# A change to a kernel

A Trainium2 kernel in raw Bass. Each change is traced through the code before it is run; then its result is given, and at the end why.

## The inputs

From the reference program:

~~~python
D_MODEL = 1024
BATCH = 1
SEQ = 512
DEPTH = 1
D_POOL = D_MODEL // 2
POOL_WINDOWS = (2, 4, 8, 16)
POOL_GROUP = D_POOL // len(POOL_WINDOWS)
D_GLA_V = D_MODEL // 2
GLA_HEADS = 4
GLA_DK = (D_GLA_V // 2) // GLA_HEADS
GLA_DV = D_GLA_V // GLA_HEADS
GLA_RANK = 16
GATE_NORM = 16.0
GLA_CHUNK = 64
D_IN = D_POOL + 2 * GLA_HEADS * GLA_DK + 2 * D_GLA_V + 2 * GLA_RANK
N_EXPERTS = 32
N_GROUPS = 4
EXPERTS_PER_GROUP = N_EXPERTS // N_GROUPS
TOP_K = 2
D_FF = 512
MOE_BLOCK = 512
EPS = 1e-6
kernel_name = "hybrid_pool_gla_groupmoe_adaln_encoder"
_drawn_inputs = setup_inputs
def setup_inputs(seed: int = 0) -> dict:
    key = jax.random.key(seed)
    ks = jax.random.split(key, 20)
    f32 = jnp.float32
    nrm = lambda k, shape, scale: jax.random.normal(k, shape, f32) * scale
    L, D = DEPTH, D_MODEL
    return {
        "x": nrm(ks[0], (BATCH, SEQ, D), 1.0),
        "c": nrm(ks[1], (BATCH, D), 1.0),
        "w_mod": nrm(ks[2], (L, D, 6 * D), 0.5 * D ** -0.5),
        "b_mod": nrm(ks[3], (L, 6 * D), 0.02),
        "w_in": nrm(ks[4], (L, D, D_IN), D ** -0.5),
        "w_pool": nrm(ks[5], (L, len(POOL_WINDOWS), POOL_GROUP, POOL_GROUP), POOL_GROUP ** -0.5),
        "pool_scale": 1.0 + nrm(ks[6], (L, D_POOL), 0.02),
        "w_gk_up": nrm(ks[7], (L, 2, GLA_RANK, GLA_HEADS * GLA_DK), GLA_RANK ** -0.5),
        "b_gk": nrm(ks[8], (L, 2, GLA_HEADS * GLA_DK), 0.1),
        "gla_norm_g": 1.0 + nrm(ks[9], (L, GLA_DV), 0.02),
        "w_out": nrm(ks[10], (L, D, D), D ** -0.5),
        "w_router": nrm(ks[11], (D, N_EXPERTS), D ** -0.5),
        "b_router": nrm(ks[12], (N_EXPERTS,), 0.01),
        "w1": nrm(ks[13], (L, N_EXPERTS, D, D_FF), D ** -0.5),
        "w3": nrm(ks[14], (L, N_EXPERTS, D, D_FF), D ** -0.5),
        "w2": nrm(ks[15], (L, N_EXPERTS, D_FF, D), D_FF ** -0.5),
        "final_g": 1.0 + nrm(ks[16], (D,), 0.02),
    }
def setup_inputs(seed=0):
    import zlib
    import numpy as np
    out = dict(_drawn_inputs(seed))
    spreads = {}
    factors = {'pool_scale': 5.452, 'b_gk': 4.255, 'gla_norm_g': 4.331, 'final_g': 2.869}
    for name, (base, spread) in spreads.items():
        noise = np.random.default_rng([zlib.crc32(name.encode()), seed]).standard_normal(out[name].shape)
        drawn = base * np.exp(spread * noise) if base else spread * noise
        out[name] = __import__('jax').numpy.asarray(drawn.astype(out[name].dtype))
    for name, factor in factors.items():
        out[name] = (out[name] * factor).astype(out[name].dtype)
    return out
~~~

## The kernel

This version passes the check below. Parts that the changes do not touch are left out, as marked.

~~~python
from contextlib import ExitStack
import numpy as np
import concourse.bass as bass
# ... lines 4 to 9 stand in the diff
AX_X = mybir.AxisListType.X
P = 128
D = 1024
S = 512
KD = D // P
NT = S // P
DG = 512
WINDOWS = (2, 4, 8, 16)
HEADS, DK, DV = 4, 64, 128
# ... lines 19 to 22 left out
E_N, G_N, EPG = 32, 4, 8
# ... lines 24 to 29 left out
UNIT = 4096
SLOTS = 8
# ... lines 32 to 37 left out
EXTRA_AHEAD = EXTRA_STEPS - EXTRA_UP + 1
A_AHEAD = Y_AHEAD = 2
SC = dict(c=(0, 8), bmod=(8, 24), pscale=(24, 28), bgk=(28, 32), ng=(32, 33), eps=(33, 34))
# ... lines 41 to 48 stand in the diff
    out, at, ed = [], 0, 0
    for w in WINDOWS:
        out.append((at, w // 2, ed))
        at += S + w - 1
# ... lines 53 to 55 left out
def constants():
    r = np.arange(P)
    cp = np.zeros((P, CP_N), np.float32)
    cp[:, 0:128] = np.eye(P)
    cp[:, 128:192] = np.arange(CAP)[None]
    cp[:, 192:200] = -CAP * np.arange(ROUNDS)[None]
    ct = np.zeros((P, CT_N), np.float32)
    ct[:, 0:512] = (np.arange(S) % CHUNK != 0)[None]
# ... lines 64 to 69 stand in the diff
    cm[:, 128:256] = same & (r[:, None] > r[None, :])
    ce = np.zeros((P, EDGE_N), np.float32)
    t = np.arange(S)
    for w, (_, _, ed) in zip(WINDOWS, POOL_AT):
        cnt = np.minimum(t - w // 2 + w - 1, S - 1) - np.maximum(t - w // 2, 0) + 1
# ... lines 75 to 79 left out
JOBS = ([f"mr{i}" for i in range(4)] + ["mcol"] + [f"xT{k}" for k in range(KD)]
        + [f"u{i}" for i in range(4)] + ["r", "q0", "q1", "k0", "k1"] + [f"gk{i}" for i in range(4)]
        + [f"v{i}" for i in range(4)] + [f"yp{i}" for i in range(4)] + [f"g{i}" for i in range(4)]
        + [f"m{a}{i + j}" for i in (4, 6) for a in "rb" for j in range(2)]
        + [f"att{d}{h}" for d in range(2) for h in range(HEADS)]
        + [f"kdt{d}{p}" for d in range(2) for p in range(2)]
# ... lines 86 to 94 stand in the diff
SU = {n: i for i, n in enumerate(STREAM)}
PRE_UNITS = len(STREAM)
SPLIT = ["u", "qk", "v", "g", "wo0", "wo1"]
DEPTH = 4
LAST_JOB = ["u3", "k1", "v3", "g3", "wo03", "wo13"]
OUT_SCALAR = ([f"mr{i}" for i in range(4)] + [f"xT{k}" for k in range(KD)]
              + [f"u{i}" for i in range(4)] + ["r", "q0", "q1", "k0", "k1"] + [f"gk{i}" for i in range(4)]
# ... lines 102 to 113 stand in the diff
def build(nc, A, out, g2_row, x1_row):
    ctx = ExitStack()
    with ctx:
        def sb(name, shape, dt=F32):
            return ctx.enter_context(nc.sbuf_tensor(name, shape, dt))
        def sem(name):
            return ctx.enter_context(nc.semaphore(name))
        first = (nc.sbuf_base + 63) // 64 * 64
        total = SLOTS * UNIT + 4 * UNIT + 3 * D + 960
        def place(name, at, shape, dt=F32):
# ... lines 124 to 130 stand in the diff
        YA = SLOTS * UNIT + 4 * UNIT
        ring = place("ring", 0, [P, SLOTS, UNIT])
        x1 = place("x1", X1, [P, NT, D])
        mid = place("mid", MID, [P, UNIT])
        low = place("low", LOW, [P, UNIT])
# ... lines 136 to 139 left out
        cat_hi = [place("pool_hi", MID + 2048, [P, 4, S], F32R), place("gla_hi", BIG, [P, 4, S], F32R)]
        cat_lo = [place("pool_lo", 5 * UNIT, [P, 4, S], F32R), place("gla_lo", 6 * UNIT, [P, 4, S], F32R)]
# ... lines 142 to 147 left out
        spread = place("spread", YA, [P, 3 * D])
# ... lines 149 to 152 left out
        extra_rows = place("extra_rows", YA, [P, D])
        y_lo = place("y_lo", YA + D, [P, D], F32R)
        slot_tok = place("slot_tok", YA + 2 * D, [P, 2, S], F32R)
        onehot_t = place("onehot", LOW, [P, NT, P], F32R)
        after = place("after", 4 * UNIT, [P, 2 * UNIT])
# ... lines 158 to 163 stand in the diff
            assert at[0] <= 960
            return keep[:, at[0] - n:at[0]]
        cp = take(CP_N)
        ident, iota, offs = cp[:, 0:128], cp[:, 128:192], cp[:, 192:200]
        cols = take(SC_N)
        col = {n: cols[:, a:b] for n, (a, b) in SC.items()}
        wrt = take(KD * E_N).rearrange("p (k e) -> p k e", k=KD)
# ... lines 171 to 176 left out
        count_i = take(PAIRS).bitcast(I32)
        modc = take(16)
        cs = take(KD)
        ssq = take(NT)
        rstd = take(NT)
# ... lines 182 to 188 stand in the diff
        v_s = scr[:, 2048:4096].rearrange("p (t c) -> p t c", t=NT)
        g_s = scr[:, 4096:6144].rearrange("p (h t) -> p h t", h=HEADS)
        up = scr[:, 4096:4096 + POOL_N]
# ... lines 192 to 202 stand in the diff
        rt_s, rt_sel, rt_a, rt_tmp = (rt[:, i * 128:(i + 1) * 128].rearrange("p (t e) -> p t e", t=NT) for i in range(4))
        rt_srt = rt[:, 512:640].rearrange("p (t g e) -> p t g e", t=NT, g=G_N)
        rt_gs, rt_goh = (rt[:, 640 + i * 16:656 + i * 16].rearrange("p (t g) -> p t g", t=NT) for i in range(2))
        rt_in, rt_oh1, rt_oh2 = (scr[:, 1024 + i * 32:1056 + i * 32].rearrange("p (t e) -> p t e", t=NT) for i in range(3))
# ... lines 207 to 210 left out
        acc = mid[:, :].rearrange("p (t n) -> p t n", t=NT)
# ... lines 212 to 219 left out
        cat = low[:, :].rearrange("p (k t) -> p k t", k=KD)
# ... lines 221 to 225 left out
        h2t = low[:, :].rearrange("p (k t) -> p k t", k=KD)
# ... lines 227 to 234 left out
        bank = [ctx.enter_context(nc.psum_tensor(f"bank{i}", [P, 512], F32)) for i in range(8)]
        def sems(names):
            return [sem(n) for n in names.split()]
        landed = [sem(f"landed{i}") for i in range(SLOTS)]
        x_in = [sem(f"x_in{t}") for t in range(NT)]
        cols_in, ident_in, keep_in, tmp_in, small_in, wr_in, bias_in = sems(
            "cols_in ident_in keep_in tmp_in small_in wr_in bias_in")
        job_done, out_scalar, out_vector = sems("job_done out_scalar out_vector")
        vector_chain, pool_chain = sems("vector_chain pool_chain")
        cs_ready, cb_ready, ssq_ready, std_ready, xn_ready = sems("cs_ready cb_ready ssq_ready std_ready xn_ready")
        h_parts, wr_parts, w_hi_ready, w_lo_ready, chunk_used = sems("h_parts wr_parts w_hi_ready w_lo_ready chunk_used")
        cat_hi_ready, cat_lo_ready, h2_hi_ready, h2_lo_ready, x1_saved = sems(
# ... lines 247 to 254 stand in the diff
        a_done, sil_ready, hid_ready, t_done, hidt_ready = sems(
# ... lines 256 to 261 stand in the diff
        w_mod, w_in, w_out = A["w_mod"][0], A["w_in"][0], A["w_out"][0]
        def rows(w):
            return w.rearrange("(k p) n -> p k n", p=P)
# ... lines 265 to 278 left out
        tail_x = ring[:, s0, :].rearrange("p (t n) -> p t n", t=NT)
        tail_g2, tail_fg = ring[:, s0 + 1, 0:D], ring[:, s0 + 1, D:2 * D]
# ... lines 281 to 294 left out
        def used_up(eng, n):
# ... lines 296 to 300 left out
            else:
                eng.wait_ge(job_done, JOB["mr" + name[1:]] + 1)
        @block.sync
        def _(sp):
# ... lines 305 to 320 left out
            for n in range(SLOTS):
                if n < PRE_SLOTS:
                    used_up(sp, [m for m in range(PRE_UNITS) if m % PRE_SLOTS == n][-1])
                elif n == PRE_SLOTS:
                    sp.wait_ge(job_done, JOB["wo13"] + 1)
                    sp.wait_ge(g2_saved, 16)
                elif n == 6:
                    sp.wait_ge(routed, 1)
                    sp.wait_ge(job_done, len(JOBS))
                    sp.wait_ge(out_vector, len(OUT_VECTOR))
# ... lines 331 to 355 left out
            sp.dma_start(tail_g2, g2_row.to_broadcast([P, D])).then_inc(tail_in, 16)
            sp.dma_start(tail_x, x1_row.rearrange("(t p) n -> p t n", p=P)).then_inc(tail_in, 16)
            sp.dma_start(tail_fg, A["final_g"].rearrange("(a n) -> a n", a=1).to_broadcast([P, D])).then_inc(tail_in, 16)
            out_r = out[0].rearrange("(t p) n -> p t n", p=P)
            for t in range(NT):
                sp.wait_ge(fin, t + 1)
                sp.dma_start(out_r[:, t, :], acc[:, t, :]).then_inc(stored, 16)
            sp.wait_ge(stored, 16 * NT)
        def full(eng, name):
            eng.wait_ge(job_done, JOB[name] + 1)
            return bank[JOB[name] % 8]
        def read_out(eng, name):
            if name in OUT_SCALAR:
                eng.wait_ge(out_scalar, OUT_SCALAR.index(name) + 1)
            else:
                eng.wait_ge(out_vector, OUT_VECTOR.index(name) + 1)
        @block.tensor
        def _(pe):
            mm = nc.tensor.matmul
            todo = iter(JOBS)
            def start(name):
                assert next(todo) == name, name
                j = JOB[name]
                if j >= 8:
                    read_out(pe, JOBS[j - 8])
                return bank[j % 8]
# ... lines 382 to 385 left out
            def mod_rows(i):
                b = start(f"mr{i}")
                w = slot_in(f"m{i}")
                for k in range(KD):
                    j = k % 4
                    last = mm(b[32 * j:32 * j + 32, :], cb[:, k, :], w[:, k, :], start=k < 4, stop=k >= 4,
                              tile_position=(0, 32 * j), skip_group_check=True)
                last.then_inc(job_done, 1)
# ... lines 394 to 401 left out
            last.then_inc(job_done, 1)
            for k in range(KD):
# ... lines 404 to 409 left out
                last.then_inc(job_done, 1)
# ... lines 411 to 415 left out
            def low_rank():
# ... lines 417 to 420 left out
                last.then_inc(job_done, 1)
            def product(unit_name, names, a_hi, a_lo, stationary_w, ready=None):
                banks = [start(n) for n in names]
                for k in range(KD):
                    c = KD * SPLIT.index(unit_name) + k
                    pe.wait_ge(w_hi_ready, c + 1)
                    pe.wait_ge(w_lo_ready, c + 1)
                    if ready is not None:
                        ready(k)
                    for i, b in enumerate(banks):
                        s_ = slice(i * P, (i + 1) * P)
                        if stationary_w:
                            last = three(b[:, :], a_hi[:, k, :], a_lo[:, k, :], w_hi[:, c % DEPTH, s_], w_lo[:, c % DEPTH, s_],
                                         k, k == KD - 1, True)
                        else:
                            ah, al = (a_hi[:, k], a_lo[:, k]) if unit_name[0] != "w" else (a_hi[k // 4][:, k % 4], a_lo[k // 4][:, k % 4])
                            last = three(b[:, :], ah[:, s_], al[:, s_], w_hi[:, c % DEPTH, :], w_lo[:, c % DEPTH, :],
                                         k, k == KD - 1, False)
                        if k == KD - 1:
                            last.then_inc(job_done, 1)
                    if k < KD - 1:
                        last.then_inc(chunk_used, 1)
# ... lines 443 to 466 left out
            for d in range(2):
                for pr in range(2):
                    b = [start(f"att{d}{2 * pr + hh}") for hh in range(2)]
                    pe.wait_ge(qe_ready, 2 * d + pr + 1)
                    for t in range(NT):
                        c = slice(t * P, (t + 1) * P)
                        for hh in range(2):
                            r = slice(hh * DK, (hh + 1) * DK)
                            last = mm(b[hh][:, c], ke[r, d, pr, c], qe[r, d, pr, c], start=True, stop=True)
                            if t == NT - 1:
                                last.then_inc(job_done, 1)
            for d in range(2):
                for pr in range(2):
# ... lines 480 to 484 left out
                    last.then_inc(job_done, 1)
            mod_pair(8)
            read_out(pe, "v3")
            for d in range(2):
                for pr in range(2):
                    read_out(pe, f"kdt{d}{pr}")
                    b = [start(f"upd{d}{pr}{par}") for par in range(2)]
                    for t in range(NT):
                        for hh in range(2):
                            for par in range(2):
# ... lines 495 to 499 left out
                                if t == NT - 1 and hh == 1:
                                    last.then_inc(job_done, 1)
            mod_pair(10)
            for pr in range(2):
# ... lines 504 to 506 left out
                for t in range(NT):
# ... lines 508 to 517 left out
                    for n, (d, ch, si) in enumerate(parts):
                        c = slice(ch * CHUNK, (ch + 1) * CHUNK)
                        for hh in range(2):
                            r = slice(hh * DK, (hh + 1) * DK)
# ... lines 522 to 555 stand in the diff
                    pe.wait_ge(h2_ready, t + 1)
                    for j in range(4):
                        k = 4 * hf + j
                        last = nc.tensor.transpose(b[:, j * P:(j + 1) * P], h2[:, t, k * P:(k + 1) * P], ident)
# ... lines 560 to 577 stand in the diff
            A1, A3, TB, Y0, Y1, G0, G1, CA = bank
            SUM_BANKS = (TB, CA, Y0, Y1)
            extra_n = pe.alloc_register("pe_extra_rounds")
# ... lines 581 to 729 left out
        def _(act):
# ... lines 731 to 750 left out
            def high_parts(c0, c1):
                for c in range(c0, c1):
                    n = SU[SPLIT[c // KD]]
                    if SPLIT[c // KD][0] == "w":
                        act.wait_ge(scaled, c - 4 * KD + 1)
                    elif c % KD == 0 or c == c0:
                        act.wait_ge(landed[n % PRE_SLOTS], 16 * (n // PRE_SLOTS + 1))
                    part_free(act, c)
                    nc.scalar.copy(w_hi[:, c % DEPTH, :], raw_chunk(c)).then_inc(w_hi_ready, 1)
            read_out(act, "mcol")
            for k in range(KD):
# ... lines 762 to 764 left out
                a(h_tmp[:, k % 2, :], b[:, :], ACT.Identity, bias=modc[:, k:k + 1], scale=modc[:, 8 + k:9 + k]).then_inc(out_scalar, 1)
# ... lines 766 to 769 left out
            for g in range(4):
                b = full(act, f"u{g}")
                o, left, _ = POOL_AT[g]
                nc.scalar.copy(up[:, o + left:o + left + S], b[:, :]).then_inc(out_scalar, 1)
            b = full(act, "r")
            nc.scalar.copy(r_t, b[0:2 * RANK, :]).then_inc(out_scalar, 1)
            high_parts(12, 20)
            for i, name in enumerate(("q0", "q1", "k0", "k1")):
                b = full(act, name)
                dst = (q_s, q_s, k_s, k_s)[i][:, i % 2, :]
                a(dst, b[:, :], ACT.Copy, scale=DK ** -0.5 if i < 2 else 1.0).then_inc(out_scalar, 1)
            for i in range(4):
                b = full(act, f"gk{i}")
                a(la[:, i // 2, i % 2, :], b[:, :], ACT.Identity, bias=col["bgk"][:, i:i + 1]).then_inc(out_scalar, 1)
# ... lines 784 to 788 left out
            for i in range(4):
                act.wait_ge(gate_exp, i + 1)
                a(bb[:, i // 2, i % 2, :], bb[:, i // 2, i % 2, :], ACT.Ln, bias=1.0).then_inc(softplus, 1)
            high_parts(24, 28)
            for g in range(4):
                b = full(act, f"yp{g}")
                a(cat[:, g, :], b[:, :], ACT.Copy, scale=col["pscale"][:, g:g + 1]).then_inc(out_scalar, 1)
            high_parts(28, 32)
            for h in range(HEADS):
                b = full(act, f"g{h}")
                a(g_s[:, h, :], b[:, :], ACT.Silu).then_inc(out_scalar, 1)
            act.wait_ge(b_ready, 4)
            def decays(i):
                d, pr = i // 2, i % 2
                a(qe[:, d, pr, :], bb[:, d, pr, :], ACT.Exp, scale=1.0 / GATE_NORM).then_inc(exp_ready, 1)
                a(ke[:, d, pr, :], bb[:, d, pr, :], ACT.Exp, scale=-1.0 / GATE_NORM).then_inc(exp_ready, 1)
                whole = bb[:, d, pr, :].rearrange("p (c n) -> p c n", n=CHUNK)[:, :, (CHUNK - 1) if d == 0 else 0]
                a(decay[:, i, :], whole, ACT.Exp, scale=1.0 / GATE_NORM).then_inc(exp_ready, 1)
            def mod_part(i):
                b = full(act, f"mr{i}")
                if i >= 6:
                    act.wait_ge(job_done, JOB[f"mb{i - 2}"] + 1)
# ... lines 811 to 818 stand in the diff
                    act.wait_ge(kd_ready, 4)
                nc.scalar.copy(kdtok[:, i // 2, i % 2, :, :].rearrange("p t c -> p (t c)"), b[:, :]).then_inc(out_scalar, 1)
            for i in range(8, 12):
                mod_part(i)
            def high_cat(k):
                nc.scalar.copy(cat_hi[k // 4][:, k % 4, :], cat[:, k, :]).then_inc(cat_hi_ready, 1)
            read_out(act, "yp3")
            act.wait_ge(job_done, JOB["upd111"] + 1)
            for k in range(4):
                high_cat(k)
            act.wait_ge(job_done, JOB["mb11"] + 1)
            act.wait_ge(g2_saved, 16)
# ... lines 831 to 856 stand in the diff
            A1, A3, TB, Y0, Y1, G0, G1, CA = bank
            extra_n = act.alloc_register("act_extra_rounds")
# ... lines 859 to 868 left out
            def gathered(q, buf, first=False):
# ... lines 870 to 873 left out
                nc.scalar.copy(slot_tok[:, buf, :], CA[:, :]).then_inc(pt_ready, 1)
                if not first:
                    act.wait_ge(yl_ready, 2 * q)
                nc.scalar.copy(w_slot[:, buf:buf + 1], A1[:, 0:1]).then_inc(w_ready, 1)
# ... lines 878 to 888 left out
            def pair(it, j, last_pair=False):
# ... lines 890 to 893 left out
                def extra_round(r):
# ... lines 895 to 900 left out
                    nc.scalar.copy(w_slot[:, nb:nb + 1], A1[:, 0:1]).then_inc(extra, 1)
# ... lines 902 to 907 left out
                    nc.scalar.copy(hid_t.rearrange("p k s -> p (k s)"), TB[:, :]).then_inc(extra, 1)
# ... lines 909 to 916 left out
                if last_pair:
                    act.wait_ge(c_done, 8 * p + 8)
                    for hf in range(2):
                        c = slice(hf * 512, (hf + 1) * 512)
                        act.wait_ge(end_ready, hf + 1)
                        nc.scalar.copy(y_hi[:, c], y_end[:, c]).then_inc(yh_ready, 1)
# ... lines 923 to 934 left out
            for t in range(NT):
                act.wait_ge(acc_done, 8 * PAIRS + 2 * t + 2)
                a(x1[:, t, :], acc[:, t, :], ACT.Square, accum_out=ssq[:, t:t + 1]).then_inc(fin_ssq, 1)
                act.wait_ge(fin_ssq, t + 1)
                a(rstd[:, t:t + 1], ssq[:, t:t + 1], ACT.Sqrt, bias=col["eps"], scale=1.0 / D).then_inc(fin_std, 1)
        @block.vector
        def _(dve):
            v = nc.vector
            n_chain = [0]
            def link(ins):
                n_chain[0] += 1
                ins.then_inc(vector_chain, 1)
                dve.wait_ge(vector_chain, n_chain[0])
            dve.wait_ge(cs_ready, 1)
            v.tensor_copy(cb, cs.unsqueeze(2).to_broadcast([P, KD, 32])).then_inc(cb_ready, 1)
            dve.wait_ge(std_ready, 1)
            link(v.reciprocal(rstd, rstd))
            for t in range(NT):
                v.tensor_scalar(xn[:, t, :], x1[:, t, :], rstd[:, t:t + 1], None, ALU.mult).then_inc(xn_ready, 1)
            b = full(dve, "mcol")
            link(v.tensor_tensor(modc, b[:, 0:16], col["bmod"], ALU.add))
            v.tensor_scalar(modc[:, 8:16], modc[:, 8:16], 1.0, None, ALU.add).then_inc(out_vector, 1)
            def low_weights(c0, c1):
                for c in range(c0, c1):
                    dve.wait_ge(w_hi_ready, c + 1)
                    v.tensor_tensor(w_lo[:, c % DEPTH, :], raw_chunk(c), w_hi[:, c % DEPTH, :].bitcast(F32),
                                    ALU.subtract).then_inc(w_lo_ready, 1)
# ... lines 962 to 972 left out
            low_weights(6, 20)
            for i in range(4):
                read_out(dve, f"gk{i}")
                y, t = la[:, i // 2, i % 2, :], bb[:, i // 2, i % 2, :]
# ... lines 977 to 982 stand in the diff
                link(v.scalar_tensor_tensor(y, y, 0.0, t, ALU.min, ALU.subtract))
                if i // 2 == 0:
                    ins = v.tensor_tensor_scan(t, reset, y, 0.0, ALU.mult, ALU.add)
                else:
                    ins = v.tensor_tensor_scan(t[:, ::-1], reset, y[:, ::-1], 0.0, ALU.mult, ALU.add)
                ins.then_inc(b_ready, 1)
            low_weights(24, 28)
            for t in range(NT):
                b = full(dve, f"v{t}")
                v.tensor_copy(v_s[:, t, :], b[:, :]).then_inc(out_vector, 1)
            low_weights(28, 32)
            read_out(dve, "k1")
            def decayed(i):
                d, pr = i // 2, i % 2
                dve.wait_ge(exp_ready, 3 * i + 3)
                v.tensor_tensor(qe[:, d, pr, :], qe[:, d, pr, :], q_s[:, pr, :], ALU.mult)
                v.tensor_tensor(ke[:, d, pr, :], ke[:, d, pr, :], k_s[:, pr, :], ALU.mult).then_inc(qe_ready, 1)
                dve.wait_ge(qe_ready, i + 1)
                v.tensor_tensor(kd[:, d, pr, :].rearrange("p (c n) -> p c n", n=CHUNK),
                                ke[:, d, pr, :].rearrange("p (c n) -> p c n", n=CHUNK),
                                decay[:, i, :].unsqueeze(2).to_broadcast([P, NCH, CHUNK]), ALU.mult).then_inc(kd_ready, 1)
            def mod_row(i):
                b = full(dve, f"mb{i}")
                c = slice((i % 2) * 512, (i % 2 + 1) * 512)
                bias = bias_b[:, (i - 4) * 512:(i - 3) * 512]
                if i < 10:
                    v.scalar_tensor_tensor((g1b, sh2b, sc2b)[(i - 4) // 2][:, c], b[:, :], 1.0 if i in (8, 9) else 0.0, bias,
# ... lines 1010 to 1022 stand in the diff
                for h in range(HEADS):
                    b = full(dve, f"att{d}{h}")
                    if d:
                        read_out(dve, f"att0{h}")
                    m = masks[:, d * P:(d + 1) * P].bitcast(I32).unsqueeze(1).to_broadcast([P, NT, P])
                    v.copy_predicated(att[:, h, :].rearrange("p (t i) -> p t i", t=NT), m,
                                      b[:, :].rearrange("p (t i) -> p t i", t=NT)).then_inc(out_vector, 1)
            mod_row(8)
            mod_row(9)
            for d in range(2):
                for pr in range(2):
# ... lines 1034 to 1039 left out
                    for i, n in enumerate(order):
# ... lines 1041 to 1043 left out
                        else:
                            s_in = st[d][:, pr, n - 1 if d == 0 else n, :]
                            ins = v.scalar_tensor_tensor(s_out, s_in, decay[:, 2 * d + pr, n:n + 1], upd(n), ALU.mult, ALU.add)
                        if i < NCH - 2:
                            link(ins)
                        else:
                            ins.then_inc(out_vector, 2)
            mod_row(10)
            mod_row(11)
            def low_cat(k):
                dve.wait_ge(cat_hi_ready, k + 1)
                v.tensor_tensor(cat_lo[k // 4][:, k % 4, :], cat[:, k, :], cat_hi[k // 4][:, k % 4, :].bitcast(F32),
                                ALU.subtract).then_inc(cat_lo_ready, 1)
            read_out(dve, "mb11")
# ... lines 1058 to 1075 stand in the diff
                return v.tensor_tensor(x1[:, t, c], x1[:, t, c], b[:, :], ALU.add).then_inc(out_vector, 1)
            for t in range(NT):
                residual(0, t)
            low_weights(44, 48)
            for t in range(NT):
                residual(1, t)
            for t in range(NT):
# ... lines 1083 to 1085 left out
                v.tensor_tensor(h2[:, t, :], h2[:, t, :], sh2b, ALU.add).then_inc(h2_ready, 1)
            dve.wait_ge(keep_in, 48)
            read_out(dve, "lg")
            gview = lambda z: z.rearrange("p t (g e) -> p t g e", g=G_N)
            big4 = [P, NT, G_N, EPG]
# ... lines 1091 to 1107 left out
            goh4 = rt_goh.unsqueeze(3).to_broadcast(big4)
            link(v.tensor_tensor(gview(rt_tmp), gview(rt_sel), goh4, ALU.mult))
            link(v.tensor_reduce(rt_in, gview(rt_tmp).rearrange("p t g e -> p t e g"), AX_X, ALU.add))
            link(v.tensor_tensor(rt_srt, rt_srt, goh4, ALU.mult))
            link(v.tensor_reduce(rt_t12, rt_srt[:, :, :, 0:2].rearrange("p t g e -> p t e g"), AX_X, ALU.add))
# ... lines 1113 to 1120 stand in the diff
            link(v.tensor_tensor(gwt[:, :, 0:E_N], gwt[:, :, 0:E_N], rt_m.unsqueeze(2).to_broadcast([P, NT, E_N]), ALU.mult))
            b = full(dve, "rk")
            v.scalar_tensor_tensor(rankm[:, :, 0:E_N], b[:, 0:NT * E_N].rearrange("p (t e) -> p t e", t=NT), 1.0, rt_a,
                                   ALU.add, ALU.mult).then_inc(out_vector, 1)
            read_out(dve, "rk")
# ... lines 1126 to 1129 left out
            v.tensor_reduce(count_f, b[:, 0:E_N].rearrange("p (a e) -> p a e", e=2), AX_X, ALU.max).then_inc(out_vector, 1)
            read_out(dve, "cnt")
            v.tensor_copy(count_i, count_f).then_inc(routed, 1)
# ... lines 1133 to 1137 left out
            def one_hot(q, off, cols_ready, cols_count):
                v.tensor_scalar(rank_pair, rankm[:, :, bass.ds(2 * q, 2)], off, None, ALU.add).then_inc(cols_ready, 1)
# ... lines 1140 to 1156 left out
            for s_, n_ in ((a_done, A_AHEAD), (y_done, Y_AHEAD), (hid_ready, 1), (hidt_ready, 1), (pt_ready, 1),
                           (yh_ready, 2), (yl_ready, 2), (extra, EXTRA_AHEAD)):
                dve.sem_inc(s_, n_)
            dve.wait_ge(routed, 1)
            dve.wait_ge(job_done, len(JOBS))
            dve.wait_ge(out_scalar, len(OUT_SCALAR))
            dve.sem_inc(moe_init, 1)
            one_hot(0, 0.0, rank_cols, 1).then_inc(p_ready, 1)
            dve.wait_ge(moe_init, 3)
# ... lines 1166 to 1176 stand in the diff
                    dve.wait_ge(y_done, 2 * p + 1 + hf + Y_AHEAD)
                    v.scalar_tensor_tensor(y_end[:, c], (Y0, Y1)[hf][:, :], w_slot[:, j % 2:j % 2 + 1], tail_g2[:, c],
                                           ALU.mult, ALU.mult).then_inc(end_ready, 1)
                for hf in range(2):
# ... lines 1181 to 1186 stand in the diff
                    dve.wait_ge(pt_psum, p + 1)
                    one_hot(p + 1, 0.0, rank_cols, p + 2).then_inc(p_ready, 1)
                add_up(p, range(4))
                dve.wait_ge(a_done, 2 * p + 2 + A_AHEAD)
                dve.wait_ge(sil_ready, p + 1)
                v.tensor_tensor(hid, sil, A3[:, :], ALU.mult).then_inc(hid_ready, 1)
                add_up(p, range(4, 8))
                def extra_round(r):
# ... lines 1195 to 1202 left out
                    v.tensor_tensor(hid_x, sil, A3[:, :], ALU.mult).then_inc(extra, 1)
# ... lines 1204 to 1210 left out
                    if last_pair:
                        ins.then_inc(extra, 1)
                        dve.sem_inc(extra_vector, 1)
# ... lines 1214 to 1225 left out
                for j in range(PPI):
                    pair(it, j)
            for j in range(PPI):
# ... lines 1229 to 1234 stand in the diff
                dve.wait_ge(fin_std, t + 1)
                v.reciprocal(rstd[:, t:t + 1], rstd[:, t:t + 1]).then_inc(fin_rec, 1)
                dve.wait_ge(fin_rec, t + 1)
                v.scalar_tensor_tensor(acc[:, t, :], acc[:, t, :], rstd[:, t:t + 1], tail_fg,
                                       ALU.mult, ALU.mult).then_inc(fin, 1)
        @block.gpsimd
        def _(pool):
            g_ = nc.gpsimd
            n_chain = [0]
            def link(ins):
                n_chain[0] += 1
                ins.then_inc(pool_chain, 1)
                pool.wait_ge(pool_chain, n_chain[0])
            pool.wait_ge(job_done, JOB["mcol"] + 1)
            g_.memset(up, 0.0).then_inc(pads_zero, 1)
            pool.wait_ge(tmp_in, 16)
            for g, w in enumerate(WINDOWS):
# ... lines 1252 to 1266 left out
                g_.tensor_tensor(u, src[:, 0:S], u, ALU.subtract).then_inc(pooled, 1)
                pool.wait_ge(pooled, g + 1)
            pool.wait_ge(job_done, JOB["g3"] + 1)
            pool.dma_start(bias_b, A["b_mod"][:, 2 * D:6 * D].to_broadcast([P, 4 * D])).then_inc(bias_in, 16)
            pool.wait_ge(qe_ready, 4)
            g_.memset(scr[:, 0:2048], 0.0).then_inc(att_zero, 1)
            def with_g1(c0, c1):
                for c in range(c0, c1):
# ... lines 1275 to 1279 left out
                    g_.tensor_tensor(w, w, g1b[:, hf * 512:(hf + 1) * 512], ALU.mult).then_inc(scaled, 1)
# ... lines 1281 to 1287 left out
            pool.wait_ge(h2_ready, NT)
            g_.memset(y_hi[:, :].bitcast(F32), 0.0)
            g_.memset(y_lo[:, :].bitcast(F32), 0.0)
            g_.memset(slot_tok[:, 1, :].bitcast(F32), 0.0)
            pool.wait_ge(x1_saved, 16)
            for t in range(NT):
                pool.wait_ge(h2_hi_ready, t + 1)
                g_.tensor_tensor(h2_lo[:, t, :], h2[:, t, :], h2_hi[:, t, :].bitcast(F32), ALU.subtract).then_inc(h2_lo_ready, 1)
# ... lines 1296 to 1301 stand in the diff
    from concourse import mybir as _mybir
    from concourse.bass_utils import run_bass_kernel_spmd as _run
    f32 = _np.float32
    z = {k: _np.asarray(v) for k, v in inputs.items()}
    cp, ct, cm, i32 = constants()
# ... lines 1307 to 1320 left out
    arrays.update(const_keep=cp, const_tmp=ct, masks=cm, iota32=i32)
# ... lines 1322 to 1332 left out
~~~

## The check

Each version is built for the chip and then run in the instruction-level simulator with its race detector on. The run must end, and the outputs must be finite and agree with the reference within bounds. A version can fail by a data race, a semaphore race, a deadlock, NaN or inf, wrong values, a read of memory that it has not written, or a refusal by the build. The simulator fills memory that was never written with NaN and refuses most reads of bytes that still belong to an earlier tile.

## Change 1, to the kernel above

~~~diff
--- before.py
+++ after.py
@@ -4,6 +4,7 @@
 from concourse import mybir
 F32 = mybir.dt.float32
 F32R = mybir.dt.float32r
+BF16 = mybir.dt.bfloat16
 I32 = mybir.dt.int32
 ALU = mybir.AluOpType
 ACT = mybir.ActivationFunctionType
@@ -41,8 +42,8 @@
 SC_N = 34
 CP = dict(ident=(0, 128), iota=(128, 192), off=(192, 200))
 CP_N = 200
-CT = dict(reset=(0, 512), ones=(512, 640), sel=(640, 768), lower=(768, 896))
-CT_N = 896
+CT = dict(reset=(0, 512), ones=(512, 640), sel=(640, 768), lower=(768, 896), fold=(896, 928))
+CT_N = 928
 CM_N = 256
 CE_N = 2 * 26
 def pool_offsets():
@@ -64,6 +65,7 @@
     ct[:, 512:640] = 1.0
     ct[0::32, 640:768] = 1.0
     ct[:, 768:896] = r[:, None] < r[None, :]
+    ct[:, 896:928] = r[:, None] % E_N == np.arange(E_N)[None]
     cm = np.zeros((P, CM_N), np.float32)
     same = r[:, None] // CHUNK == r[None, :] // CHUNK
     cm[:, 0:128] = same & (r[:, None] <= r[None, :])
@@ -86,9 +88,9 @@
         + [f"m{a}{8 + j}" for a in "rb" for j in range(2)]
         + [f"upd{d}{p}{par}" for d in range(2) for p in range(2) for par in range(2)]
         + [f"m{a}{10 + j}" for a in "rb" for j in range(2)]
-        + [f"o{h}" for h in range(HEADS)] + ["ss"] + [f"rb{h}" for h in range(HEADS)]
+        + [f"o{h}" for h in range(HEADS)] + [f"rb{h}" for h in range(HEADS)]
         + [f"wo{hf}{t}" for hf in range(2) for t in range(NT)]
-        + [f"hT{t}{hf}" for t in range(NT) for hf in range(2)] + ["lg", "rk", "cnt"])
+        + [f"hT{t}{hf}" for t in range(NT) for hf in range(2)] + ["lgT", "lg", "rk", "cnt"])
 JOB = {n: i for i, n in enumerate(JOBS)}
 assert len(JOB) == len(JOBS)
 STREAM = (["m0", "m1", "m2", "m3", "u", "qk", "v", "g"] + [f"m{i}" for i in range(4, 12)] + ["wo0", "wo1"])
@@ -102,12 +104,12 @@
               + [f"yp{i}" for i in range(4)] + [f"g{i}" for i in range(4)]
               + [f"mr{i}" for i in range(4, 8)]
               + [f"kdt{d}{p}" for d in range(2) for p in range(2)]
-              + [f"mr{i}" for i in range(8, 12)] + ["ss"]
-              + [f"hT{t}{hf}" for t in range(NT) for hf in range(2)] + ["lg"])
+              + [f"mr{i}" for i in range(8, 12)] + [f"o{h}" for h in range(HEADS)]
+              + [f"hT{t}{hf}" for t in range(NT) for hf in range(2)] + ["lgT", "lg"])
 OUT_VECTOR = (["mcol"] + [f"v{i}" for i in range(4)] + [f"mb{i}" for i in range(4, 8)]
               + [f"att{d}{h}" for d in range(2) for h in range(HEADS)] + ["mb8", "mb9"]
               + [f"upd{d}{p}{par}" for d in range(2) for p in range(2) for par in range(2)]
-              + ["mb10", "mb11"] + [n for h in range(HEADS) for n in (f"o{h}", f"rb{h}")]
+              + ["mb10", "mb11"] + [f"rb{h}" for h in range(HEADS)]
               + [f"wo{hf}{t}" for hf in range(2) for t in range(NT)] + ["rk", "cnt"])
 assert sorted(OUT_SCALAR + OUT_VECTOR) == sorted(JOBS)
 PRE_USES = [len(range(i, PRE_UNITS, PRE_SLOTS)) if i < PRE_SLOTS else 0 for i in range(SLOTS)]
@@ -124,7 +126,7 @@
             n = 1
             for d_ in shape[1:]:
                 n *= d_
-            assert at + n <= total
+            assert at + n <= total or dt == BF16
             return nc.alloc_sbuf_tensor_at(name, shape, dt, offset=first + 4 * at)
         assert first + 4 * total <= nc.sbuf_usable_end
         X1, BIG, MID, LOW = (SLOTS * UNIT + i * UNIT for i in range(4))
@@ -158,6 +160,7 @@
         mrow = after[:, 0:1024].rearrange("p (a n) -> p a n", a=2)
         g2row = after[0:1, 1024:2048]
         bias_b = after[:, UNIT:2 * UNIT]
+        sq = after[:, UNIT + 2048:2 * UNIT].rearrange("p (h t) -> p h t", h=HEADS)
         at = [0]
         def take(n):
             at[0] += n
@@ -182,7 +185,6 @@
         b_rt = take(E_N)
         rank_pair = take(NT * 2).rearrange("p (t e) -> p t e", t=NT)
         decay = take(4 * NCH).rearrange("p (a c) -> p a c", a=4)
-        rst = take(NT * HEADS)
         scr = ring[:, 6:SLOTS, :].rearrange("p a n -> p (a n)")
         q_s = scr[:, 0:1024].rearrange("p (a t) -> p a t", a=2)
         k_s = scr[:, 1024:2048].rearrange("p (a t) -> p a t", a=2)
@@ -192,11 +194,17 @@
         modr = scr[:, 4096:6144]
         base = 4096 + POOL_N
         ct = scr[:, base:base + CT_N + EDGE_N]
-        reset, ones, sel, lower = ct[:, 0:512], ct[:, 512:640], ct[:, 640:768], ct[:, 768:896]
+        reset, ones, sel, lower, fold = (ct[:, a:b] for a, b in CT.values())
         edge = ct[:, CT_N:CT_N + EDGE_N]
         base += CT_N + EDGE_N
-        ta, tb = scr[:, base:base + 528], scr[:, base + 528:base + 1056]
-        base += 1056
+        ta, tb = spread[:, 2 * D:2 * D + 528], scr[:, base:base + 528]
+        rst = logits_t = tb[:, 0:512]
+        base += 528
+        base = (base + 15) // 16 * 16
+        flags = place("flags", 6 * UNIT + base, [P, 3, P], BF16)
+        lower_b, ones_b = flags[:, 0, :], flags[:, 1, :]
+        chosen_b = flags[:, 2, :].rearrange("p (t e) -> p t e", t=NT)
+        base += 192
         assert base <= 2 * UNIT
         att = scr[:, 0:2048].rearrange("p (h n) -> p h n", h=HEADS)
         rt = scr[:, 1280:2048]
@@ -247,8 +255,8 @@
             "cat_hi_ready cat_lo_ready h2_hi_ready h2_lo_ready x1_saved")
         pads_zero, pooled, neg_abs, gate_exp, softplus, b_ready = sems("pads_zero pooled neg_abs gate_exp softplus b_ready")
         exp_ready, qe_ready, kd_ready, att_zero = sems("exp_ready qe_ready kd_ready att_zero")
-        sq_ready, rst_ready, norm_gate, scaled, h2_ready, chosen, routed = sems(
-            "sq_ready rst_ready norm_gate scaled h2_ready chosen routed")
+        ss_done, ss_root, rst_ready, cat_ready, scaled, h2_ready, lgt_done, lgt_out, chosen, routed = sems(
+            "ss_done ss_root rst_ready cat_ready scaled h2_ready lgt_done lgt_out chosen routed")
         g2_saved, moe_init = sems("g2_saved moe_init")
         rank_cols, p_ready, gath, rows_ready, turned, xg_ready, pt_psum, pt_ready, w_ready = sems(
             "rank_cols onehot_ready gathered rows_ready turned xg_ready pt_psum pt_ready w_ready")
@@ -256,6 +264,7 @@
             "up_done sil_ready hid_ready hid_transposed hidt_ready")
         y_done, yh_ready, yl_ready, c_done, acc_done = sems("down_done yh_ready yl_ready combined acc_done")
         extra, extra_vector, extra_c = sems("extra_step extra_vector extra_combined")
+        fin_add, end_pool = sems("fin_add end_pool")
         end_ready, tail_in, fin_mul, fin_ssq, fin_std, fin_rec, fin, stored = sems(
             "end_ready tail_in fin_mul fin_ssq fin_std fin_rec fin stored")
         block = ctx.enter_context(nc.Block())
@@ -522,34 +531,46 @@
                             last = mm(b[hh][:, c], st[d][r, pr, si, :], qe[r, d, pr, c], start=False, stop=n == len(parts) - 1)
                             if t == NT - 1 and n == len(parts) - 1:
                                 last.then_inc(job_done, 1)
-            b = start("ss")
-            for h in range(HEADS):
-                pe.wait_ge(sq_ready, h + 1)
-                for t in range(NT):
-                    i = h * NT + t
-                    last = mm(b[:, i:i + 1], cat[:, 4 + h, t * P:(t + 1) * P], ones[:, 0:1], start=True, stop=True)
-            last.then_inc(job_done, 1)
-            pe.wait_ge(rst_ready, 1)
-            for h in range(HEADS):
-                b = start(f"rb{h}")
-                for t in range(NT):
-                    i = h * NT + t
-                    last = mm(b[:, t * P:(t + 1) * P], rst[:, i:i + 1].to_broadcast([P, P]), ident, start=True, stop=True)
-                last.then_inc(job_done, 1)
+            squares = bank[JOB["rb3"] % 8]
+            def sums_of_squares():
+                read_out(pe, "mb11")
+                for h in range(HEADS):
+                    read_out(pe, f"o{h}")
+                    last = mm(squares[32 * h:32 * h + 32, :], ones[:, 0:32], sq[:, h, :], start=True, stop=True,
+                              tile_position=(0, 32 * h), skip_group_check=True)
+                last.then_inc(ss_done, 1)
+            def norms_spread():
+                pe.wait_ge(rst_ready, 1)
+                for h in range(HEADS):
+                    b = norm_banks[h]
+                    r_ = slice(32 * h, 32 * h + 32)
+                    mm(b[:, :], sel[r_, :], rst[r_, :], start=True, stop=True, tile_position=(32 * h, 0)).then_inc(job_done, 1)
             def cat_parts(k):
                 pe.wait_ge(cat_hi_ready, k + 1)
                 pe.wait_ge(cat_lo_ready, k + 1)
+            def cat_parts_and_norms(k):
+                if k == 1:
+                    sums_of_squares()
+                elif k == 3:
+                    norms_spread()
+                cat_parts(k)
+            norm_banks = [start(f"rb{h}") for h in range(HEADS)]
             for hf in range(2):
-                product(f"wo{hf}", [f"wo{hf}{t}" for t in range(NT)], cat_hi, cat_lo, False, cat_parts)
+                product(f"wo{hf}", [f"wo{hf}{t}" for t in range(NT)], cat_hi, cat_lo, False,
+                        cat_parts if hf else cat_parts_and_norms)
             pe.wait_ge(keep_in, 48)
-            lg = bank[JOB["lg"] % 8]
+            lgt, lg = bank[JOB["lgT"] % 8], bank[JOB["lg"] % 8]
+            assert (JOB["lgT"] - 8, JOB["lg"] - 8) == (JOB["hT00"], JOB["hT01"])
             def router(t):
                 read_out(pe, f"hT{t}1")
                 for k in range(KD):
-                    last = mm(lg[:, t * E_N:(t + 1) * E_N], h2t[:, k, t * P:(t + 1) * P], wrt[:, k, :],
-                              start=k == 0, stop=k == KD - 1)
-                return last
-            assert JOB["lg"] - 8 == JOB["hT00"]
+                    j = k % 4
+                    last = mm(lgt[32 * j:32 * j + 32, t * P:(t + 1) * P], wrt[:, k, :], h2t[:, k, t * P:(t + 1) * P],
+                              start=k < 4, stop=k >= 4, tile_position=(0, 32 * j), skip_group_check=True)
+                last.then_inc(lgt_done, 1)
+            def logits(t):
+                pe.wait_ge(lgt_out, t + 1)
+                return mm(lg[:, t * E_N:(t + 1) * E_N], logits_t[:, t * P:(t + 1) * P], fold, start=True, stop=True)
             for t in range(NT):
                 for hf in range(2):
                     b = start(f"hT{t}{hf}")
@@ -560,18 +581,23 @@
                     last.then_inc(job_done, 1)
                 if t > 0:
                     router(t - 1)
+                if t > 1:
+                    logits(t - 2)
+            start("lgT")
+            router(NT - 1)
             start("lg")
-            router(NT - 1).then_inc(job_done, 1)
+            logits(NT - 2).then_inc(job_done, 1)
+            logits(NT - 1).then_inc(job_done, 1)
             b = start("rk")
             pe.wait_ge(chosen, 1)
             for t in range(NT):
                 for u in range(t + 1):
-                    last = mm(b[:, t * E_N:(t + 1) * E_N], lower if u == t else ones, rt_a[:, u, :],
+                    last = mm(b[:, t * E_N:(t + 1) * E_N], lower_b if u == t else ones_b, chosen_b[:, u, :],
                               start=u == 0, stop=u == t)
             last.then_inc(job_done, 1)
             b = start("cnt")
             for u in range(NT):
-                last = mm(b[:, 0:E_N], ones, rt_a[:, u, :], start=u == 0, stop=u == NT - 1)
+                last = mm(b[:, 0:E_N], ones_b, chosen_b[:, u, :], start=u == 0, stop=u == NT - 1)
             last.then_inc(job_done, 1)
             pe.wait_ge(out_vector, len(OUT_VECTOR))
             pe.wait_ge(out_scalar, len(OUT_SCALAR))
@@ -811,8 +837,7 @@
                 nc.scalar.copy(mrow[:, i % 2, :], b[:, :]).then_inc(out_scalar, 1)
             for i in range(4):
                 decays(i)
-            for i in range(4, 8):
-                mod_part(i)
+                mod_part(4 + i)
             for i in range(4):
                 b = full(act, f"kdt{i // 2}{i % 2}")
                 if i == 0:
@@ -831,26 +856,36 @@
             high_parts(32, 36)
             for h in range(HEADS):
                 b = full(act, f"o{h}")
-                a(cat[:, 4 + h, :], b[:, :], ACT.Square).then_inc(sq_ready, 1)
-            b = full(act, "ss")
-            a(rst, b[:, 0:NT * HEADS], ACT.Sqrt, bias=col["eps"], scale=1.0 / DV).then_inc(out_scalar, 1)
+                a(cat[:, 4 + h, :], b[:, :], ACT.Copy, scale=col["ng"])
+                a(sq[:, h, :], b[:, :], ACT.Square).then_inc(out_scalar, 1)
+            act.wait_ge(ss_done, 1)
+            a(rst, bank[JOB["rb3"] % 8][:, :], ACT.Sqrt, bias=col["eps"], scale=1.0 / DV).then_inc(ss_root, 1)
             for k in range(4, KD):
-                read_out(act, f"rb{k - 4}")
+                high_parts(4 * KD + k, 4 * KD + k + 1)
+                act.wait_ge(cat_ready, k - 3)
                 high_cat(k)
-            high_parts(36, 48)
+            high_parts(40, 48)
             for t in range(NT):
                 read_out(act, f"wo1{t}")
                 a(h2[:, t, :], x1[:, t, :], ACT.Square, accum_out=ssq[:, t:t + 1]).then_inc(ssq_ready, 1)
                 act.wait_ge(ssq_ready, NT + t + 1)
                 a(rstd[:, t:t + 1], ssq[:, t:t + 1], ACT.Sqrt, bias=col["eps"], scale=1.0 / D).then_inc(std_ready, 1)
             act.wait_ge(job_done, JOB["wo13"] + 1)
+            def partial_sums(t):
+                act.wait_ge(lgt_done, t + 1)
+                c = slice(t * P, (t + 1) * P)
+                nc.scalar.copy(logits_t[:, c], bank[JOB["lgT"] % 8][:, c]).then_inc(lgt_out, 1)
             for t in range(NT):
                 for hf in range(2):
                     b = full(act, f"hT{t}{hf}")
                     dst = h2t[:, 4 * hf:4 * hf + 4, t * P:(t + 1) * P]
                     nc.scalar.copy(dst, b[:, :].rearrange("p (k t) -> p k t", k=4)).then_inc(out_scalar, 1)
+                if t > 0:
+                    partial_sums(t - 1)
                 if t < NT - 1:
                     nc.scalar.copy(h2_hi[:, t, :], h2[:, t, :]).then_inc(h2_hi_ready, 1)
+            partial_sums(NT - 1)
+            act.sem_inc(out_scalar, 1)
             b = full(act, "lg")
             a(rt_s.rearrange("p t e -> p (t e)"), b[:, 0:NT * E_N], ACT.Sigmoid).then_inc(out_scalar, 1)
             nc.scalar.copy(h2_hi[:, NT - 1, :], h2[:, NT - 1, :]).then_inc(h2_hi_ready, 1)
@@ -977,6 +1012,8 @@
                 v.scalar_tensor_tensor(t, y, -1.0, y, ALU.mult, ALU.min).then_inc(neg_abs, 1)
             low_weights(20, 24)
             dve.wait_ge(tmp_in, 16)
+            v.tensor_copy(lower_b, lower)
+            v.tensor_copy(ones_b, ones)
             for i in range(4):
                 dve.wait_ge(softplus, i + 1)
                 y, t = la[:, i // 2, i % 2, :], bb[:, i // 2, i % 2, :]
@@ -1010,13 +1047,17 @@
                                            ALU.add, ALU.add).then_inc(out_vector, 1)
                 else:
                     v.tensor_tensor(g2row[:, c], b[0:1, :], bias[0:1, :], ALU.add).then_inc(out_vector, 1)
-            for i in range(4):
-                decayed(i)
             dve.wait_ge(h_parts, KD)
             dve.wait_ge(wr_parts, 1)
             dve.wait_ge(bias_in, 16)
-            for i in range(4, 8):
-                mod_row(i)
+            decayed(0)
+            decayed(1)
+            mod_row(4)
+            mod_row(5)
+            decayed(2)
+            decayed(3)
+            mod_row(6)
+            mod_row(7)
             dve.wait_ge(att_zero, 1)
             dve.wait_ge(small_in, 48)
             for d in range(2):
@@ -1058,18 +1099,17 @@
             for k in range(4):
                 low_cat(k)
             low_weights(32, 36)
-            read_out(dve, "ss")
+            dve.wait_ge(ss_root, 1)
             v.reciprocal(rst, rst).then_inc(rst_ready, 1)
             for h in range(HEADS):
-                b = full(dve, f"o{h}")
-                b2 = full(dve, f"rb{h}")
-                v.tensor_tensor(cat[:, 4 + h, :], b2[:, :], g_s[:, h, :], ALU.mult).then_inc(norm_gate, 1)
-                dve.wait_ge(norm_gate, h + 1)
-                v.scalar_tensor_tensor(cat[:, 4 + h, :], b[:, :], col["ng"], cat[:, 4 + h, :], ALU.mult, ALU.mult).then_inc(out_vector, 2)
-            for h in range(HEADS):
-                dve.wait_ge(cat_hi_ready, 4 + h + 1)
+                b = full(dve, f"rb{h}")
+                o_ = cat[:, 4 + h, :]
+                v.tensor_tensor(o_, b[:, :], o_, ALU.mult).then_inc(out_vector, 1)
+                read_out(dve, f"rb{h}")
+                v.tensor_tensor(o_, o_, g_s[:, h, :], ALU.mult).then_inc(cat_ready, 1)
+                low_weights(4 * KD + 4 + h, 4 * KD + 5 + h)
                 low_cat(4 + h)
-            low_weights(36, 44)
+            low_weights(40, 44)
             def residual(hf, t):
                 b = full(dve, f"wo{hf}{t}")
                 c = slice(hf * 512, (hf + 1) * 512)
@@ -1113,8 +1153,8 @@
             first_of(rt_oh1, rt_in, rt_t12[:, :, 0], EPG, iota_e)
             first_of(rt_oh2, rt_in, rt_t12[:, :, 1], EPG, iota_e, taken=rt_oh1)
             link(v.tensor_tensor(rt_oh1, rt_oh1, rt_oh2, ALU.add))
-            v.tensor_tensor(gview(rt_a), goh4, rt_oh1.unsqueeze(2).to_broadcast(big4), ALU.mult).then_inc(chosen, 1)
-            dve.wait_ge(chosen, 1)
+            link(v.tensor_tensor(gview(rt_a), goh4, rt_oh1.unsqueeze(2).to_broadcast(big4), ALU.mult))
+            v.tensor_copy(chosen_b, rt_a).then_inc(chosen, 1)
             link(v.tensor_tensor(gwt[:, :, 0:E_N], rt_a, rt_s, ALU.mult))
             link(v.tensor_reduce(rt_m, gwt[:, :, 0:E_N], AX_X, ALU.add))
             link(v.reciprocal(rt_m, rt_m))
@@ -1166,11 +1206,11 @@
             def at_the_end(p, j):
                 dve.wait_ge(tail_in, 48)
                 dve.wait_ge(acc_done, 8 * p + 8)
-                for t in range(NT):
+                for t in range(2):
                     v.tensor_tensor(acc[:, t, :], acc[:, t, :], tail_g2, ALU.mult).then_inc(fin_mul, 1)
-                for t in range(NT):
+                for t in range(2):
                     dve.wait_ge(fin_mul, t + 1)
-                    v.tensor_tensor(acc[:, t, :], acc[:, t, :], tail_x[:, t, :], ALU.add)
+                    v.tensor_tensor(acc[:, t, :], acc[:, t, :], tail_x[:, t, :], ALU.add).then_inc(fin_add, 1)
                 dve.wait_ge(w_ready, p + 1)
                 for hf in range(2):
                     c = slice(hf * 512, (hf + 1) * 512)
@@ -1181,6 +1221,7 @@
                     c = slice(hf * 512, (hf + 1) * 512)
                     dve.wait_ge(yh_ready, 2 * p + 3 + hf)
                     v.tensor_tensor(y_lo[:, c], y_end[:, c], y_hi[:, c].bitcast(F32), ALU.subtract).then_inc(yl_ready, 1)
+                dve.wait_ge(fin_add, 2)
             def pair(it, j, last_pair=False):
                 p = it * PPI + j
                 if not last_pair:
@@ -1229,6 +1270,8 @@
                 pair(ITERS - 1, j, j == PPI - 1)
             for g in range(8):
                 dve.wait_ge(c_done, 8 * PAIRS + g + 1)
+                if g >= 4:
+                    dve.wait_ge(end_pool, g // 2 - 1)
                 ins = add_group(g, SUM_BANKS[g % 4])
                 ins.then_inc(acc_done, 1)
             for t in range(NT):
@@ -1296,6 +1339,11 @@
             pool.wait_ge(h2_lo_ready, NT)
             pool.wait_ge(job_done, JOB["hT31"] + 1)
             g_.memset(mid[:, :], 0.0).then_inc(moe_init, 2)
+            pool.wait_ge(tail_in, 48)
+            pool.wait_ge(fin_mul, 1)
+            for t in range(2, NT):
+                link(g_.tensor_tensor(acc[:, t, :], acc[:, t, :], tail_g2, ALU.mult))
+                g_.tensor_tensor(acc[:, t, :], acc[:, t, :], tail_x[:, t, :], ALU.add).then_inc(end_pool, 1)
 def kernel(**inputs):
     import numpy as _np
     import concourse.bacc as _bacc
~~~

### Trace

1. Hunks in order.
- `BF16` name; `CT` gains `fold` (896:928, `CT_N` 928), filled with `r % 32 == e`.
- `JOBS`: "ss" out, "lgT" in. `OUT_SCALAR` gains `o0..o3`, "lgT"; `OUT_VECTOR` keeps only `rb{h}`.
- `place` assert relaxed for BF16; `sq` = last 2048 columns of `after`, inside `bias_b`.
- `ta` moves into `spread`; `rst` and `logits_t` alias `tb`; `flags` (BF16) placed in ring slot 7.
- New semaphores `ss_done ss_root cat_ready lgt_done lgt_out fin_add end_pool`.
- PE: `sums_of_squares` and `norms_spread` inside `wo0`; router into `lgt`, fold matmul into `lg`; BF16 rank/count matmuls.
- ACT: `mod_part` interleaved with `decays`; Copy and Square of `o{h}`; `partial_sums`; `act.sem_inc(out_scalar, 1)`.
- DVE: `lower_b`, `ones_b`, `chosen_b` copies; reordered `decayed`/`mod_row`; new norm loop; tail split with Pool.
- Pool: tail of `acc[:, 2:4]`.

2. Bank numbers. Counting `JOBS`: mr0-3 = 0-3, mcol 4, xT 5-12, u 13-16, r 17, q/k 18-21, gk 22-25, v 26-29, yp 30-33, g 34-37, mr4 mr5 mb4 mb5 38-41, mr6 mr7 mb6 mb7 42-45, att 46-53, kdt 54-57, 58-61, upd 62-69, mr10 mr11 mb10 mb11 70-73, o 74-77, rb 78-81, wo 82-89, hT 90-97, lgT 98, lg 99. So `lgT - 8` = 90 = hT00 and `lg - 8` = 91 = hT01: the assert holds. `squares` is bank 81 % 8 = 1, `lgt` bank 2, `lg` bank 3; hT00..hT31 use banks 2,3,4,5,6,7,0,1. `start` order o, rb, wo, hT, lgT, lg matches `JOBS`.

3. Space. POOL_N is about 511·4+30 = 2074, base 6170, plus 928+52 = 7150, plus 528 = 7678, rounded 7680, plus 192 = 7872 ≤ 8192. `flags` is 384 BF16 = 192 words. It fits.

4. Deadlock around `wo0`? `start("wo00")` (82) reads out o0; wo03 reads out o3, now on ACT after `high_parts(32, 36)`, which needs `scaled` only and free slots from the "g" product. At k=1 the squares go to bank 1, and ACT waits `ss_done`. DVE `low_cat(0..3)`, `low_weights(32,36)` precede `ss_root`, so k=0..3 are fed. At k=3 `norms_spread` waits `rst_ready`, then raises `job_done` to JOB["rb3"]+1 before the wo jobs. ACT `high_parts(36,37)` needs slot 0 free after chunk 32, already used. The chain k=4..7 runs rb → `cat_ready` → `high_cat` → `low_cat`. No cycle appears in the printed lines; `part_free` is left out.

5. Bank 1 reuse. rb3's matmul overwrites `squares` after `rst_ready`, which follows `ss_root`, attached to the Sqrt that read it. Ordered. `sq` overlays the bias of mb8..mb11; ACT waited `job_done` ≥ mb11+1 and `g2_saved` ≥ 16, and Square h follows `full(o{h})`, whose `start` read out upd jobs only up to index 69. Order against DVE's `mod_row(11)` rests on `g2_saved`, whose increment is left out.

6. `a(cat[:, 4+h], b, Copy)` has no increment; the Square behind it carries `out_scalar`. DVE reads `o_` only after `ss_root` and `full(rb h)`. The Trainium skill ("PSUM — Partial Sum Buffer") states that the ScalarE queue is strict FIFO; the later increment covers the copy only by that order. Possible, not certain.

7. Router bank `lgt` (bank 2), two engines. PE order:
- t=0: hT00 (bank 2), hT01.
- t=1: hT10, hT11, `router(0)`: `read_out(hT01)` covers ACT's read of hT00; writes lgt[:, 0:128], all four quadrants (`32*j`, j = 0..3); `lgt_done` = 1.
- t=2: hT20, hT21, `router(1)`: waits `read_out(hT11)`, writes lgt[:, 128:256]; only then `logits(0)` waits `lgt_out` ≥ 1.
- t=3: `router(2)`, then `logits(1)` waits `lgt_out` ≥ 2.

ACT order: t=0 copies hT00, hT01. t=1 copies hT10, hT11 (incrementing `out_scalar`), then `partial_sums(0)`: waits `lgt_done` ≥ 1, reads bank 2 columns 0:128 on 128 partitions.
Question: does `router(1)` wait for `partial_sums(0)`? Its only wait is `read_out(pe, "hT11")`, met by the copy issued before `partial_sums(0)`. `start("hT20")` reads out job 86 = wo10 and `start("hT21")` job 87, both on DVE. `lgt_out` ≥ 1 is waited after `router(1)`. So the PE write of columns 128:256 and the ACT read of columns 0:128 of bank 2 have no edge in either direction. The Trainium skill ("PSUM — Partial Sum Buffer") states that two engines on one bank × quadrant collide even on disjoint columns. The same gap holds for `router(2)` against `partial_sums(1)` (`lgt_out` ≥ 2 comes after it) and for `router(3)` against `partial_sums(2)`: `start("lgT")` reads out hT00 only, `router(3)` hT31, copied before `partial_sums(2)`. This is an unordered bank conflict in the program text, on every schedule.

8. Accumulation in `lgt`. Each `router(t)` starts all four quadrants at k<4 and adds at k≥4 before the next start; a later start clears bits, not data. The fold sums partitions with `r % 32 == e`, the four partial sums. Values are right. `logits(0)` on bank 3 follows `read_out(hT01)`.

9. `out_scalar` counts. With hT31 at position N+8, "lgT" is N+9 and "lg" N+10. `act.sem_inc(out_scalar, 1)` is a sequencer increment. PE's `read_out(hT31)` needs N+8; could the `sem_inc` supply it? It sits behind `act.wait_ge(lgt_done, 4)`, which follows `router(3)`, which waited N+8. Closed. `job_done`: `logits(2)` makes lgT, `logits(3)` makes lg, so `full(act, "lg")` sees both.

10. BF16 flags. `lower_b`, `ones_b` are written after `tmp_in`, with no increment; many linked DVE ops follow before `chosen`. `chosen_b` is copied after the `link` on `rt_a`. 0/1 values are exact in BF16, and both matmul operands are BF16. The bytes lie past `tb`; the later expert DMA to slots 6+ waits `job_done` ≥ len(JOBS).

11. Reordered decays. `decayed(2)` needs `exp_ready` 9, after `mod_part(5)`; `mod_part(6)` waits mb4, a PE job that needs mr4 read out. DVE `mod_row(4)` needs the same and `bias_in`, issued after g3. No cycle.

12. Tail. Pool waits `fin_mul` ≥ 1, behind `acc_done` ≥ 8p+8, and touches `acc[:, 2:4]`; DVE waits `end_pool` ≥ 1 for g=4,5 and ≥ 2 for g=6,7, matching tiles 2 and 3; `fin_add` ≥ 2 covers tiles 0, 1. Ordered.

13. Weighing. The bank 2 overlap of step 7 has no closing line and should be met at `router(1)` against `partial_sums(0)`. The points in steps 5 and 6 come earlier but are only possible and are of the same class. The forecast is a data race, a PSUM bank conflict.

Verdict before the run: it fails with a data race (chance of passing: 22 in 100).

### Result

The version failed with a data race.

~~~text
PsumBankConflict: PSUM bank conflict (core 0): Activation READ(bank2) and the earlier PE WRITE(bank2) both use PSUM bank 2, partitions 0-31, and nothing orders them: the earlier instruction is PE instruction #989 and engine Activation is only synchronized with PE instructions through #976.
Prior Instruction I-1905 :  PE Matmult out=[dt.float32@bank2_set+128:[[512, 32], [1, 128]]] in=[dt.float32@low_52_set+2176:[[4096, 128], [1, 128]], dt.float32@keep_54_set+362:[[960, 128], [1, 32]]] start_tensor_calc=False stop_tensor_calc=True tile_size=(128, 32) tile_position=(0, 0) 
Current Instruction I-5898 : ACT TensorCopy wait:S[lgt_done]>=1 out=[dt.float32@ring_49_set+31700:[[32768, 128], [1, 128]]] in=[dt.float32@bank2_set:[[512, 128], [1, 128]]]  update:S[lgt_out]++1
  F
~~~

## Trying a fix

Step 7 found it. The earlier PE WRITE, I-1905 at bank2_set+128, is `router(1)`; the Activation READ of columns 0:128, I-5898, is `partial_sums(0)`. PE instruction #989 lies beyond #976. `router(t)` must wait for the previous copy's `lgt_out` count.

~~~diff
--- before.py
+++ after.py
@@ -564,4 +564,6 @@
             def router(t):
                 read_out(pe, f"hT{t}1")
+                if t > 0:
+                    pe.wait_ge(lgt_out, t)
                 for k in range(KD):
                     j = k % 4
~~~

Each `router(t)` now starts after `partial_sums(t - 1)` has left bank 2, which also closes `router(2)` and `router(3)`. No cycle arises: that copy needs `lgt_done` >= t and copies through `hT{t}1`, whose transposes PE issues before `router(t)`. No count or space changes. The remaining risk is a hidden fault in the BF16 flags or the split tail, whose surrounding lines are partly left out. Chance of passing: 80 in 100.

The patched version passed the check.

The run confirms that the wait on `lgt_out` in `router(t)` closes the overlap and that nothing behind it fails the check; the patched version was not run on a chip. It cures the fault with an order that bank 2 needs. TensorE gives up overlapping `router(t)` with the preceding copy. The waits in `logits(0)` to `logits(2)` now repeat that wait. Putting the tiles in different banks would also do.

## Why change 1 failed

The deciding rule comes from the Trainium skill ("PSUM — Partial Sum Buffer"): two engines on one bank × quadrant must be ordered, whatever the columns. In the original kernel ACT read the router's bank only after `full(act, "lg")`, so every router matmul was complete before the read.

By that page, an overlap in time on a chip raises `PSUM_COLLISION`, and colliding reads mostly return wrong data (not run).

The trace in hindsight. Step 7 decided it and holds. Its further pairs, `router(2)` and `router(3)` against the preceding `partial_sums`, are ordered by the same wait in the patched version.

Step 3 is false at "plus 928+52 = 7150": it guessed the left-out `EDGE_N`. The message puts `logits_t` at `ring_49_set+31700`, so `tb` starts at 31700 − 24576 = 7124, then 7652, rounded 7664, total 7856, not 7872. It still fits.

Steps 4 and 5 rested on left-out lines (`part_free`, the `g2_saved` increment). The patched version keeps the code doubted in steps 5 and 6, so the simulator accepts both; on a chip they are not run.

To carry over. When a change makes two engines use one PSUM bank in turns, such as one reading tile by tile while TensorE writes later tiles into other columns, check that every such pair of accesses in one bank × quadrant is ordered, one way or the other. If a pair is not, add a wait (here each write after the previous read; reading only after all writes, as the original kernel did, also orders them) or give the tiles different banks or quadrants, since disjoint columns of one bank × quadrant still collide.
